# A change to a kernel

A Trainium2 kernel in raw Bass. Each change is traced through the code before it is run; then its result is given, and at the end why.

## The inputs

From the reference program:

~~~python
D_MODEL = 1024
BATCH = 1
SEQ = 256
DEPTH = 1
HEAD_DIM = 64
FOX_HEADS = 8
NSA_HEADS = 8
NSA_GROUPS = 2
NSA_HPG = NSA_HEADS // NSA_GROUPS
BRANCH_WIDTH = 512
N_BRANCH = 2
N_NSA_BRANCH = 3
ROPE_DIM = HEAD_DIM // 4
ROPE_THETA = 500000.0
Q_BLOCK = 128
CMP_LEN = 32
CMP_STRIDE = 16
CMP_HIDDEN = 2 * HEAD_DIM
SLC_LEN = 64
SLC_TOP = 16
WINDOW = 512
FORGET_BIAS_INIT = 4.0
FORCED_SCORE = 1e9
NEG_INF = -1e30
PEER_HEADS = 8
N_KEYS = 128
N_EXPERTS = N_KEYS * N_KEYS
PEER_QDIM = 256
PEER_TOPK = 16
PEER_CHUNK = 128
RMS_EPS = 1e-6
KV_WIDTH = NSA_GROUPS * HEAD_DIM
IN_SPLITS = (BRANCH_WIDTH, BRANCH_WIDTH, BRANCH_WIDTH, FOX_HEADS, BRANCH_WIDTH,
             KV_WIDTH, KV_WIDTH, KV_WIDTH, KV_WIDTH, KV_WIDTH, KV_WIDTH,
             NSA_HEADS * N_NSA_BRANCH, N_BRANCH * D_MODEL)
D_IN = sum(IN_SPLITS)
DELTA_HEAD_DIM = 128
DELTA_WIDTH = D_MODEL // 2
N_DELTA_HEADS = DELTA_WIDTH // DELTA_HEAD_DIM
SHORT_CONV = 5
CHUNK = 64
POOL_WINDOWS = (2, 4, 8, 16)
def setup_inputs(seed=0):
    out = dict(first_inputs(seed))
    for name, value in second_inputs(seed + 1).items():
        if name != "x":
            out[name + "_2"] = value
    return out
def setup_inputs(seed=0):
    import zlib
    import numpy as np
    out = dict(_drawn_inputs(seed))
    spreads = {}
    factors = {'norm_mix': 4.918,
     'fox_f_bias': 16.986,
     'nsa_cmp_pos': 7.747,
     'norm_ffn': 17.191,
     'norm_mix_w_2': 3.113,
     'head_norm_w_2': 5.809,
     'pool_scale_2': 4.03,
     'norm_ffn_w_2': 4.252,
     'norm_final_w_2': 8.081}
    for name, (base, spread) in spreads.items():
        noise = np.random.default_rng([zlib.crc32(name.encode()), seed]).standard_normal(out[name].shape)
        drawn = base * np.exp(spread * noise) if base else spread * noise
        out[name] = __import__('jax').numpy.asarray(drawn.astype(out[name].dtype))
    for name, factor in factors.items():
        out[name] = (out[name] * factor).astype(out[name].dtype)
    return out
~~~

## The kernel

This version passes the check below. Parts that the changes do not touch are left out, as marked.

~~~python
import concourse.bass as bass
from concourse import mybir
from contextlib import ExitStack
F32 = mybir.dt.float32
F32R = mybir.dt.float32r
U32 = mybir.dt.uint32
ALU = mybir.AluOpType
ACT = mybir.ActivationFunctionType
AX = mybir.AxisListType
P = 128
D = 1024
KB = D // P
S = 256
NT = S // P
HW = 1024
PW = 2048
BANK = 512
DH = 64
HEADS = 8
NCMP, CMP_LEN, CMP_STRIDE = 15, 32, 16
TOPK = 16
NKEYS = 128
NEXP, CAP = 16, 32
EPS = 1e-6
NEG = -1e30
SCALE = DH ** -0.5
RING1, RING2, RING3 = 4, 8, 16
# ... lines 28 to 34 left out
class Carve:
    def __init__(self, tile):
        self.tile, self.at = tile, 0
    def __call__(self, *shape):
        n = 1
        for x in shape:
            n *= x
        part = self.tile[:, self.at:self.at + n]
        self.at += n
        names = "abcd"[:len(shape)]
        if len(shape) > 1:
            part = part.rearrange(f"p ({' '.join(names)}) -> p {' '.join(names)}", **dict(zip(names, shape)))
        return part
# ... lines 48 to 53 left out
    def issue(self, sync, g, src, turn=0):
# ... lines 55 to 59 left out
def build_kernel(nc, A, out):
    ctx = ExitStack()
    with ctx:
        def sb(stack, name, shape, dt=F32):
            return stack.enter_context(nc.sbuf_tensor(name, shape, dt))
        stage_sems = []
        def lasting_sem(name):
            return ctx.enter_context(nc.semaphore(name))
# ... lines 68 to 75 left out
        ident = sb(ctx, "ident", [P, P])
# ... lines 77 to 79 left out
        ps = ctx.enter_context(nc.psum_tensor("ps", [P, 8, BANK], F32))
        arena = sb(ctx, "arena", [P, NKEYS * S])
# ... lines 82 to 88 left out
        def link(eng, name, s):
            old = links.get(name)
            links[name] = Link(eng, s, old.n if old else 0)
            return links[name]
        class T:
            pass
        T.nc, T.A, T.ctx, T.sb, T.sem, T.link, T.ps = nc, A, ctx, sb, sem, link, ps
        T.chain_act, T.chain_dve = chain_act, chain_dve
        T.ident, T.h, T.gains, T.ss = ident, h, gains, ss
        T.out, T.arena = out, arena
        T.ring1, T.ring2_sems, T.ring3_sems = ring1, ring2_sems, ring3_sems
        def stream1(g):
            return A["stream1"][g]
        T.stream1 = stream1
        def stream2(g):
            return A["stream2"][g]
        T.stream2 = stream2
# ... lines 106 to 119 left out
        T.hT_stack = ExitStack()
        T.hT = sb(T.hT_stack, "hT", [P, KB, S])
        T.split_stack = ExitStack()
# ... lines 123 to 127 left out
        T.hT = sb(ctx, "hT2", [P, KB, S])
# ... lines 129 to 131 left out
    T.parts = r("h_parts", (2, KB, S))
    T.w_parts = r("w_parts", (2, 2, HW))
def front(T, name, gain, ring, g0, groups, small, refill, xs=None):
    nc, ps, hT, h, ss = T.nc, T.ps, T.hT, T.h, T.ss
# ... lines 136 to 143 left out
    stack = ExitStack()
# ... lines 145 to 148 left out
        for mode, pieces, dst, func in groups:
# ... lines 150 to 162 left out
    with nc.Block() as block:
# ... lines 164 to 167 left out
        def _(act):
# ... lines 169 to 189 left out
            def body(group, p, n, i):
                mode, dst, func = group
# ... lines 192 to 201 left out
        def _(dve):
# ... lines 203 to 209 left out
            def split_low(u, i):
                dve.wait_ge(w_high, i * 8 + (u + 1))
                high, low = parts_of(u)
# ... lines 213 to 227 left out
        def _(pe):
# ... lines 229 to 239 left out
            def body(group, p, n, i):
                mode, bank = group[0], n % 4
                pe.wait_ge(bank_free, i * 4 + (KB + n - 3))
                for half in range(2):
# ... lines 244 to 256 left out
                    if per == 2:
                        ring.arrived(pe, g, i * 2)
                        w = raw(2 * n + half)
                        for t in range(NT):
                            at = t * S + half * P
# ... lines 262 to 278 left out
FQ, FK, NQ, KSL, KWN, KC, VC, MERGE = 0, 4, 8, 12, 14, 16, 17, 18
# ... lines 280 to 285 left out
def mixer1(T):
    nc, A, ps, sem = T.nc, T.A, T.ps, T.sem
    stack = ExitStack()
    sb = lambda name, shape: T.sb(stack, name, shape)
    h, hT, ident, ring = T.h, T.hT, T.ident, T.ring1
# ... lines 291 to 303 left out
    loads = [(small_w[:, :, :], "small_w"), (tables[:, :, :], "tables"), (tables_cmp[:, :, :], "tables_cmp"),
# ... lines 305 to 348 left out
    def gate_split_low(pool, u):
        pool.wait_ge(gate_high, u + 1)
        high, low = gate_parts(u)
# ... lines 352 to 364 left out
    def gate_keep(act, pair):
        act.wait_ge(gate_done, 2 * pair + 2)
        at = MERGE + 2 * pair
        nc.scalar.activation(proj[:, at:at + 2, :].rearrange("p b s -> p (b s)"), ps[:, 7, :], ACT.Copy).then_inc(gate_kept, 1)
    with nc.Block() as block:
# ... lines 370 to 378 left out
        def _(pe):
# ... lines 380 to 385 left out
            def compress(i):
# ... lines 387 to 389 left out
                for ll in range(8):
                    for grp in range(2):
                        lo, at = DH * grp, 64 * grp + 32 * (ll % 2)
# ... lines 393 to 415 left out
            for j in range(2):
                pe.wait_ge(hsum_ready, j + 1)
                for grp in range(2):
                    for par in range(2):
                        at = 64 * grp + 32 * par
# ... lines 421 to 507 left out
FOX, CMP, SLC, WIN = range(4)
def attention(T, stack, proj, vtok, gates, clog, kcmp, vcmp, causal, mask_cmp, sel8,
              gate_split_high, gate_split_low, gate_unit, gate_keep):
    nc, A, ps, sem = T.nc, T.A, T.ps, T.sem
# ... lines 512 to 531 left out
    with nc.Block() as block:
# ... lines 533 to 541 left out
        def _(pe):
# ... lines 543 to 545 left out
            def score(n):
# ... lines 547 to 550 left out
                rows = slice(t * P, (t + 1) * P)
                for hp in range(2):
                    pair = 2 * hg + hp
                    halves = [(par, slice(DH * par, DH * (par + 1)), 2 * pair + par, sc(n)[:, par, hp, 0:w]) for par in range(2)]
# ... lines 555 to 566 left out
            def transposes(n):
# ... lines 568 to 572 left out
                for q in range(4):
                    for b in range(blocks):
                        cols = slice(0, NCMP) if kind == CMP else slice(b * P, (b + 1) * P)
                        rows = NCMP if kind == CMP else P
                        at = ps[0:rows, 4 + q // 2, (q % 2) * S + b * P:(q % 2) * S + (b + 1) * P]
                        last = nc.tensor.transpose(at, lg[:, n % LB, q, cols], T.ident[:, :])
                last.then_inc(pt_ps, 1)
            def values(n):
# ... lines 581 to 587 left out
                rows = NCMP if kind == CMP else P
# ... lines 589 to 635 left out
        def _(act):
# ... lines 637 to 644 left out
            def evacuate(n):
# ... lines 646 to 649 left out
                rows, blocks = (NCMP, 1) if kind == CMP else (P, t + 1)
                src = ps[0:rows, 4:6, :].rearrange("p c (q b s) -> p (c q) b s", q=2, b=2)[:, :, 0:blocks, :]
# ... lines 652 to 674 left out
    h, ident = T.h, T.ident
    with nc.Block() as block:
# ... lines 677 to 681 left out
        def _(pe):
# ... lines 683 to 695 left out
            for c in range(8):
# ... lines 697 to 699 left out
                for t in range(NT):
                    at = t * S + (c % 2) * P
# ... lines 702 to 727 left out
def peer(T):
    nc, A, ps, sem, ring = T.nc, T.A, T.ps, T.sem, T.ring1
    h, hT, ident, ss = T.h, T.hT, T.ident, T.ss
    arena = T.arena
    stack = ExitStack()
# ... lines 733 to 751 left out
    spare = T.sb(stack, "peer_slot", [P, 2 * D])
# ... lines 753 to 770 left out
    with nc.Block() as block:
# ... lines 772 to 793 left out
        def _(pe):
# ... lines 795 to 817 left out
            def scores(hd):
# ... lines 819 to 821 left out
                for t in range(NT):
                    for c in range(2):
                        at = (2 * t + c) * NKEYS
# ... lines 825 to 897 left out
        def _(dve):
# ... lines 899 to 905 left out
            def split_low(u):
                dve.wait_ge(w_high, u + 1)
                high, low = parts_of(u)
# ... lines 909 to 935 left out
            def pairs(u):
# ... lines 937 to 952 left out
            def experts_of(u):
                full = [P, 2, TOPK, TOPK]
# ... lines 955 to 1022 left out
            for t in range(NT):
                nc.vector.tensor_tensor(h[:, t, :], h[:, t, :], ps[:, 4 + 2 * t:6 + 2 * t, :].rearrange("p b d -> p (b d)"),
                                        ALU.add).then_inc(peer_res, 1)
# ... lines 1026 to 1028 left out
def norm_tokens(T, name, sync_extra):
    nc, A, ps, sem, h, ss = T.nc, T.A, T.ps, T.sem, T.h, T.ss
    stack = ExitStack()
# ... lines 1032 to 1035 left out
    with nc.Block() as block:
# ... lines 1037 to 1048 left out
        def _(dve):
            link = T.link(dve, "dve", T.chain_dve)
            dve.wait_ge(squares, NT)
            nc.vector.tensor_scalar(ss[:, 2:4], ss[:, 0:2], 1.0 / D, EPS, ALU.mult, ALU.add).then_inc(mean, 1)
# ... lines 1053 to 1070 left out
DHEADS, DK, CH = 4, 128, 64
NU = NT * 2 * DHEADS
# ... lines 1073 to 1075 left out
LEVELS = 6
def second_block(T):
    nc, A, ps, sem = T.nc, T.A, T.ps, T.sem
    h, hT, ident = T.h, T.hT, T.ident
    ring = T.ring2 = Ring(T.arena[:, 0:RING2 * PW].rearrange("p (n c) -> p n c", n=RING2), RING2, *T.ring2_sems)
    high = T.arena[:, RING2 * PW:]
    T.expert_ring = ExpertRing(T.arena, *T.ring3_sems)
# ... lines 1083 to 1086 left out
    stack = ExitStack()
    sb = lambda name, *shape: T.sb(stack, name, [P, *shape])
    high_c = Carve(high)
    utok = high_c(2, NT, 256)
    pool_m = high_c(NT, 4, S)
    qkv = high_c(12, S)
    more = Carve(high[:, 8192:])
    vT = more(DHEADS, S)
    xs = more(NT, D)
# ... lines 1096 to 1102 stand in the diff
    ab_w = sb("ab_w", KB, 16)
    pool_w = sb("pool_w", 4, P)
    pool_scale = sb("pool_scale", 4)
    head_norm = sb("head_norm", 1)
# ... lines 1107 to 1113 stand in the diff
    c2 = sem("second_consts")
    def refill(sync):
        for dst, name in loads:
            sync.dma_start(dst, A[name]).then_inc(c2, 16)
        for g in range(RING2, G2_EXP):
            ring.issue(sync, g, T.stream2(g))
    def small(pe, done):
        pe.wait_ge(c2, 16 * len(loads))
        for t in range(NT):
# ... lines 1123 to 1132 left out
    T.low = T.sb(stack, "low", [P, 4 * PW])
# ... lines 1134 to 1140 left out
    qkT = qk_high(2, DHEADS, S)
    part = lambda i: (qkT[:, i, :, :], qkT[:, i, :, :], vT[:, :, :])[i] if i < 2 else vT[:, :, :]
    abr = sb("abr", 6, NT, 2, DHEADS)
    beta, g_ = abr[:, 4, :, :, :], abr[:, 5, :, :, :]
# ... lines 1145 to 1147 left out
    pool_ps, pool_sb, pool2_ps, g_in, g_exp, al_exp, a_in = (sem(f"pl_{n}") for n in ("ps", "sb", "ps2", "g_in", "g_exp", "al_exp", "a_in"))
    with nc.Block() as block:
        @block.scalar
        def _(act):
            link = T.link(act, "act", T.chain_act)
            for b in range(8):
                nc.scalar.activation(part(b // 4)[:, b % 4, :], qkv[:, b, :], ACT.Copy, scale=conv_w[:, b, 2:3]).then_inc(centre, 1)
# ... lines 1155 to 1159 left out
            nc.scalar.activation(abr[:, 0, :, :, :], ab[:, :, :, 0, :], ACT.Copy).then_inc(a_in, 1)
            nc.scalar.activation(beta, ab[:, :, :, 1, :], ACT.Sigmoid).then_inc(ab_in, 1)
# ... lines 1162 to 1171 left out
            nc.scalar.activation(a_log[:, :], a_log[:, :], ACT.Exp).then_inc(al_exp, 1)
# ... lines 1173 to 1175 left out
            for n, b in enumerate((2, 3, 0, 1)):
                act.wait_ge(kv_ps, n + 1)
                nc.scalar.activation(tok2[:, b // 2, b % 2, :, :], ps[:, 4 + b, :].rearrange("p (h d) -> p h d", h=DHEADS),
                                     ACT.Copy).then_inc(kv_sb, 1)
            act.wait_ge(pool_ps, 4)
            nc.scalar.activation(dp[:, :, :].rearrange("p g s -> p (g s)"), ps[:, 0:2, :].rearrange("p b c -> p (b c)"),
                                 ACT.Copy).then_inc(pool_sb, 1)
# ... lines 1183 to 1186 left out
        def _(dve):
# ... lines 1188 to 1203 left out
            nc.vector.tensor_tensor(abr[:, 0, :, :, :], abr[:, 0, :, :, :], dtb, ALU.add).then_inc(g_in, 1)
# ... lines 1205 to 1210 left out
            nc.vector.tensor_scalar(rs[:, :], ps[:, 0, 0:16], EPS, None, ALU.add).then_inc(ss_sb, 1)
# ... lines 1212 to 1214 left out
            for i in range(2):
                nc.vector.tensor_tensor(diag[:, 8 * i:8 * i + 8, :], ident[:, :].unsqueeze(1).broadcast_to([P, 8, P]),
                                        rs[:, 8 * i:8 * i + 8].unsqueeze(2).broadcast_to([P, 8, P]), ALU.mult).then_inc(diag_ready, 1)
# ... lines 1218 to 1228 left out
        def _(pe):
            for b in range(DHEADS):
                pe.wait_ge(taps_ready, b + 1)
                for n, tap in enumerate((2, 0, 1, 3, 4)):
                    off = tap - 2
                    lo, hi = max(0, -off), min(S, S - off)
                    at = (b % 2) * S
# ... lines 1236 to 1252 left out
            for b in (2, 3, 0, 1):
                if b == 0:
                    pe.wait_ge(kv_ready, 4)
                src = (qkT[:, 1, :, :], vT[:, :, :])[b // 2]
                for hd in range(DHEADS):
                    last = nc.tensor.transpose(ps[:, 4 + b, hd * P:(hd + 1) * P], src[:, hd, (b % 2) * P:(b % 2 + 1) * P], ident[:, :])
                last.then_inc(kv_ps, 1)
            for i in range(4):
                for t in range(NT):
                    last = nc.tensor.matmul(ps[:, i // 2, (i % 2) * S:(i % 2 + 1) * S], utok[:, i // 2, t, (i % 2) * P:(i % 2 + 1) * P],
                                            pool_m[:, t, i, :], start=(t == 0), stop=(t == NT - 1))
                last.then_inc(pool_ps, 1)
            pe.wait_ge(pool_sb, 1)
# ... lines 1266 to 1318 stand in the diff
        def _(pool):
# ... lines 1320 to 1372 stand in the diff
    with nc.Block() as block:
        @block.gpsimd
        def _(pool):
            for n in range(STEPS):
                lev, b = n // 4, n % 4
                if n >= 2:
# ... lines 1379 to 1385 stand in the diff
                    nc.gpsimd.tensor_tensor(grp(kdec, g), tok2[:, 0, g // 2, :, :],
                                            scal[:, 2, 4 * g:4 * g + 4].unsqueeze(2).broadcast_to([P, 4, P]), ALU.mult)
        @block.tensor
        def _(pe):
            def inner(n):
                lev, b = n // 4, n % 4
                pe.wait_ge(alt_ready, n + 1)
                if n >= 2:
                    if n - 2 < 4:
                        pe.wait_ge(x_done, xs_after(n - 2))
                    else:
                        pe.wait_ge(p_sb, n - 5)
# ... lines 1398 to 1405 stand in the diff
                if lev == 0:
                    return
                pe.wait_ge(p_sb, n - 3)
# ... lines 1409 to 1417 stand in the diff
                if n + 1 < STEPS:
                    inner(n + 1)
                outer(n)
        @block.scalar
        def _(act):
            for n in range(4, STEPS):
# ... lines 1424 to 1452 stand in the diff
    wu_ps, w_sb, u_sb, v_ps, v_sb, s_ps, s_sb, o_ps, o_sb, o_sum, on_sq, on_ps, on_ms, on_rt, on_r, o_ready = (sem(f"scan_{n}") for n in (
        "wu_ps", "w_sb", "u_sb", "v_ps", "v_sb", "s_ps", "s_sb", "o_ps", "o_sb", "o_sum", "on_sq", "on_ps", "on_ms", "on_rt", "on_r", "o_ready"))
    on_diag, on_bc = sem("scan_on_diag"), sem("scan_on_bc")
    orn = T.sb(stack, "orn", [P, 8])
    odiag = kb_[:, 0:8, :]
    steps = [(st, d) for st in range(4) for d in range(2)]
    def place(st, d):
        c = st if d == 0 else 3 - st
        t, lo = c // 2, CH * (c % 2)
        return c, (2 * t + d) * 4, slice(lo, lo + CH), t, c % 2
    with nc.Block() as block:
        @block.tensor
        def _(pe):
# ... lines 1466 to 1476 stand in the diff
                    pe.wait_ge(u_sb, b)
            pe.wait_ge(w_sb, 4)
            for st in range(4):
                both = [(2 * st + d, d, *place(st, d)) for d in range(2)]
                if st:
                    pe.wait_ge(s_sb, 2 * st)
                    for q in range(4):
                        for n, d, c, u0, cols, t, half in both:
# ... lines 1485 to 1487 left out
                pe.wait_ge(v_sb, 2 * st + 2)
                if st < 3:
                    for q in range(4):
                        for n, d, c, u0, cols, t, half in both:
                            last = nc.tensor.matmul(ps[:, 6 + d, q * P:(q + 1) * P], kdec[cols, u0 + q, :], vnew[cols, d, q, :], start=True, stop=True)
                            if q == 3:
                                last.then_inc(s_ps, 1)
                if st:
                    pe.wait_ge(o_sb, 2 * st)
                for q in range(4):
                    dst = [ps[:, 4 + d, q * CH:(q + 1) * CH] for d in range(2)]
                    if st:
# ... lines 1500 to 1506 stand in the diff
            for hd in range(DHEADS):
                for t in range(NT):
                    last = nc.tensor.matmul(ps[:, 0, hd * NT + t:hd * NT + t + 1], od[:, 1, hd, t * P:(t + 1) * P], ones[:, 0:1],
                                            start=True, stop=True)
            last.then_inc(on_ps, 1)
            for b in range(2):
                pe.wait_ge(on_diag, b + 1)
                nc.tensor.matmul(ps[:, 2 + b, :], ones[:, :], odiag[:, 4 * b:4 * b + 4, :].rearrange("p a c -> p (a c)"),
                                 start=True, stop=True).then_inc(on_bc, 1)
        @block.vector
        def _(dve):
# ... lines 1518 to 1524 stand in the diff
                for n, d, c, u0, cols, t, half in both:
                    if st:
                        dve.wait_ge(v_ps, n - 1)
                        dve.wait_ge(o_ps, n - 1)
                        nc.vector.tensor_tensor(vnew[cols, d, :, :], u_[cols, u0:u0 + 4, :], bank4(2 + d)[cols], ALU.subtract).then_inc(v_sb, 1)
                    else:
                        nc.vector.tensor_copy(vnew[cols, d, :, :], u_[cols, u0:u0 + 4, :]).then_inc(v_sb, 1)
                for n, d, c, u0, cols, t, half in both:
# ... lines 1533 to 1535 left out
                    if st == 0:
                        nc.vector.tensor_copy(state[:, d, :, :], bank4(6 + d)).then_inc(s_sb, 1)
# ... lines 1538 to 1549 left out
            nc.vector.tensor_scalar(orn[:, :], ps[:, 0, 0:8], 1.0 / DK, EPS, ALU.mult, ALU.add).then_inc(on_ms, 1)
            link(nc.vector.scalar_tensor_tensor(o, o, head_norm[:, 0:1], z[:, :, :], ALU.mult, ALU.mult))
            dve.wait_ge(on_rt, 1)
            link(nc.vector.reciprocal(orn[:, :], orn[:, :]))
            for b in range(2):
                nc.vector.tensor_tensor(odiag[:, 4 * b:4 * b + 4, :], ident[:, :].unsqueeze(1).broadcast_to([P, 4, P]),
                                        orn[:, 4 * b:4 * b + 4].unsqueeze(2).broadcast_to([P, 4, P]), ALU.mult).then_inc(on_diag, 1)
            for b in range(2):
                dve.wait_ge(on_bc, b + 1)
                nc.vector.tensor_tensor(oT[:, 2 * b:2 * b + 2, :], o[:, 2 * b:2 * b + 2, :], ps[:, 2 + b, :].rearrange("p (a s) -> p a s", a=2),
                                        ALU.mult).then_inc(o_ready, 1)
        @block.scalar
# ... lines 1562 to 1568 stand in the diff
                nc.scalar.activation(od[:, d, :, c * CH:(c + 1) * CH], ps[:, 4 + d, 0:S].rearrange("p (h s) -> p h s", h=4),
                                     ACT.Copy).then_inc(o_sb, 1)
            act.wait_ge(on_ms, 1)
            nc.scalar.activation(orn[:, :], orn[:, :], ACT.Sqrt).then_inc(on_rt, 1)
    res2 = sem("res2")
    with nc.Block() as block:
        @block.sync
        def _(sync):
            for i in range(RING2):
                sync.wait_ge(ring.used, G2_EXP - RING2 + i + 1)
# ... lines 1579 to 1590 left out
        def _(dve):
            for c in range(4):
                dve.wait_ge(ring.used, G2_OUT + c + 1)
                x = h[:, :, 256 * c:256 * (c + 1)]
                nc.vector.tensor_tensor(x, x, ps[:, c, :].rearrange("p (t c) -> p t c", t=NT), ALU.add).then_inc(res2, 1)
    stack.close()
    experts(T)
def experts(T):
    nc, A, ps, sem = T.nc, T.A, T.ps, T.sem
    h, hT, ident, ring = T.h, T.hT, T.ident, T.expert_ring
# ... lines 1601 to 1610 left out
    stack = ExitStack()
    sb = lambda name, *shape: T.sb(stack, name, [P, *shape])
    router_w, ones, iota_s, tokid = sb("router_w", KB, NEXP), sb("ones2", P), sb("iota_s", S), sb("tokid", NT)
    probs, st = sb("probs", NT, NEXP), sb("st", 3, NT)
# ... lines 1615 to 1618 left out
    cols = sb("cols", 2, NEXP)
    xe = sb("xe", KB, CAP)
    og = sb("og", S)
    loads = [(router_w[:, :, :], "router_w"), (ones[:, :], "ones"), (iota_s[:, :], "iota_s"), (tokid[:, :], "tokid")]
    c3 = sem("expert_consts")
    def refill(sync):
        for dst, name in loads:
            sync.dma_start(dst, A[name]).then_inc(c3, 16)
        for i in range(RING2, RING3):
            sync.dma_start(ring.piece(i), A["experts_in"][0, i // KB, i % KB]).then_inc(ring.loaded[i], 16)
    def small(pe, done):
        pe.wait_ge(c3, 16 * len(loads))
# ... lines 1631 to 1639 left out
    with nc.Block() as block:
        @block.vector
        def _(dve):
# ... lines 1643 to 1645 left out
            nc.vector.tensor_tensor(probs[:, :, :], lgt, st[:, 0, :].unsqueeze(2).broadcast_to([P, NT, NEXP]), ALU.subtract).then_inc(ex_sub, 1)
# ... lines 1647 to 1649 left out
            nc.vector.tensor_tensor(probs[:, :, :], probs[:, :, :], st[:, 2, :].unsqueeze(2).broadcast_to([P, NT, NEXP]), ALU.mult).then_inc(ex_p, 1)
# ... lines 1651 to 1663 left out
            nc.vector.tensor_tensor(diag[:, :, :], place_f[:, :].unsqueeze(1).broadcast_to([NEXP, NEXP, CAP]),
                                    ident[0:NEXP, 0:NEXP].unsqueeze(2).broadcast_to([NEXP, NEXP, CAP]), ALU.mult).then_inc(rep_ready, 1)
# ... lines 1666 to 1673 left out
        def _(act):
            act.wait_ge(ex_sub, 1)
            nc.scalar.activation(probs[:, :, :], probs[:, :, :], ACT.Exp).then_inc(ex_exp, 1)
            nc.scalar.activation(xs_parts[:, 0, :, :], xs[:, :, :], ACT.Copy).then_inc(xs_high, 1)
# ... lines 1678 to 1714 left out
    with nc.Block() as block:
        @block.sync
        def _(sync):
            def load(q, pair):
# ... lines 1719 to 1721 left out
                src = A["experts_in"][e, r // KB, r % KB] if r < 2 * KB else A["experts_down"][e, r - 2 * KB]
# ... lines 1723 to 1779 left out
        def _(act):
# ... lines 1781 to 1800 left out
            nc.scalar.activation(h[:, 1, :], gained, ACT.Copy, scale=ss[:, 3:4]).then_inc(o_normed[1], 1)
        @block.vector
        def _(dve):
# ... lines 1804 to 1815 left out
            for half in range(2):
                for t in range(NT):
                    cols_h = slice(half * BANK, (half + 1) * BANK)
                    dve.wait_ge(out_ps, 2 * half + t + 1)
                    nc.vector.tensor_tensor(h[:, t, cols_h], h[:, t, cols_h], ps[:, 2 * t + half, :], ALU.add).then_inc(h_ready, 1)
            dve.wait_ge(o_squares, 4)
            link(nc.vector.tensor_tensor(ss[:, 0:2], ssq[:, 0:2], ssq[:, 2:4], ALU.add))
            nc.vector.tensor_scalar(ss[:, 2:4], ss[:, 0:2], 1.0 / D, EPS, ALU.mult, ALU.add).then_inc(o_mean, 1)
# ... lines 1824 to 1837 left out
def host_arrays(inputs):
# ... lines 1839 to 1848 left out
    cols = lambda g: g.reshape(KB, P).T
# ... lines 1850 to 1855 left out
    parts, at = {}, 0
# ... lines 1857 to 1895 left out
    out["a_log"] = np.broadcast_to(np.concatenate([f["a_log_fwd_2"][0], f["a_log_bwd_2"][0]]), (P, 8))
    out["dt_bias"] = np.broadcast_to(np.concatenate([f["dt_bias_fwd_2"][0], f["dt_bias_bwd_2"][0]]), (P, 8))
    out["router_w"] = f["router_w_2"][0].reshape(KB, P, NEXP).transpose(1, 0, 2)
    out["experts_in"] = np.stack([f["expert_w_gate_2"][0].reshape(NEXP, KB, P, PW), f["expert_w_up_2"][0].reshape(NEXP, KB, P, PW)], axis=1)
    out["experts_down"] = (f["expert_w_down_2"][0].reshape(NEXP, 4, 4, P, 2, BANK).transpose(0, 4, 2, 3, 1, 5)
                           .reshape(NEXP, KB, P, PW))
    out["ones"] = np.ones((P, P), f32)
    out["iota_s"] = np.broadcast_to(np.arange(S, dtype=f32), (P, S))
# ... lines 1904 to 1918 stand in the diff
        lo = win // 2
        for t in range(S):
            a, b = max(t - lo, 0), min(t + win - lo, S)
            pm[a:b, n, t] = f32(1.0) / f32(b - a)
            pm[t, n, t] -= 1.0
    out["pool_m"] = pm.reshape(NT, P, 4, S).transpose(1, 0, 2, 3)
    def tables(positions):
        inv = np.power(f32(500000.0), -np.arange(0, 16, 2, dtype=f32) / f32(16))
# ... lines 1927 to 1932 left out
        return np.stack([cos, sin], axis=1)
# ... lines 1934 to 1952 left out
def kernel(**inputs):
# ... lines 1954 to 1958 left out
    A = {name: nc.dram_tensor(f"in_{name}", a.shape, mybir.dt.from_np(a.dtype), kind="ExternalInput").ap()
# ... lines 1960 to 1964 left out
~~~

## The check

Each version is built for the chip and then run in the instruction-level simulator with its race detector on. The run must end, and the outputs must be finite and agree with the reference within bounds. A version can fail by a data race, a semaphore race, a deadlock, NaN or inf, wrong values, a read of memory that it has not written, or a refusal by the build. The simulator fills memory that was never written with NaN and refuses most reads of bytes that still belong to an earlier tile. The race detector takes semaphore waits and drains, with what follows from them, as order. Queue order serves between TensorE's matmuls and transposes, except in the row-tile case below; on another engine it does not order a compute instruction's write after an earlier compute instruction's read, whatever the distance. It also counts as data races, when nothing orders them, two engines on one PSUM bank and 32-partition quadrant, reads included; two matmuls from different row tiles of one tiling mode into one bank and quadrant; and two Pool instructions in which different Q7 cores both read or both write the same 16 partitions, the cores being counted from each operand's start partition. A wait on an engine's compute instruction covers its earlier compute instructions. Most reads of SBUF or PSUM bytes last written under another tensor's name are refused, padding included.

## Change 1, to the kernel above

~~~diff
--- before.py
+++ after.py
@@ -1096,7 +1096,8 @@
     dp = more(4, S)
     z = more(DHEADS, S)
     oT = more(KB, S)
-    masks = sb("masks", 2, LEVELS + 1, P)
+    masks = sb("masks", 2, LEVELS, CH)
+    inc, inc_own, decay_mask, eye_own = sb("inc", 2, P), sb("inc_own", 2, CH), sb("decay_mask", 2, CH), sb("eye_own", CH)
     same_chunk = sb("same_chunk", P)
     ones = sb("ones", P)
     conv_w = sb("conv_w", 12, 5)
@@ -1107,7 +1108,8 @@
     a_log = sb("a_log", 8)
     dt_bias = sb("dt_bias", 8)
     tok2 = sb("tok2", 2, NT, DHEADS, P)
-    loads = [(pool_m, "pool_m"), (masks[:, :, :, :], "masks"), (same_chunk[:, :], "same_chunk"), (ones[:, :], "ones"),
+    loads = [(pool_m, "pool_m"), (masks[:, :, :, :], "masks"), (inc[:, :, :], "inc"), (inc_own[:, :, :], "inc_own"),
+             (decay_mask[:, :, :], "decay_mask"), (eye_own[:, :], "eye_own"), (same_chunk[:, :], "same_chunk"), (ones[:, :], "ones"),
              (conv_w[:, :, :], "conv_w"), (ab_w[:, :, :], "ab_w"), (pool_w[:, :, :], "pool_w"),
              (pool_scale[:, :], "pool_scale"), (head_norm[:, :], "head_norm"), (a_log[:, :], "a_log"),
              (dt_bias[:, :], "dt_bias")]
@@ -1266,53 +1268,64 @@
             for i in range(4):
                 last = nc.tensor.matmul(ps[:, 2 + i // 2, (i % 2) * S:(i % 2 + 1) * S], pool_w[:, i, :], dp[:, i, :], start=True, stop=True)
             last.then_inc(pool2_ps, 1)
-    delta(T, stack, z, oT, masks, same_chunk, ones, head_norm, tok2, qkT, beta, g_)
-def delta(T, stack, z, oT, masks, same_chunk, ones, head_norm, tok2, qkT, beta, g_):
+    delta(T, stack, z, oT, masks, inc, inc_own, decay_mask, eye_own, same_chunk, ones, head_norm, tok2, qkT, beta, g_)
+def delta(T, stack, z, oT, masks, inc, inc_own, decay_mask, eye_own, same_chunk, ones, head_norm, tok2, qkT, beta, g_):
     nc, A, ps, sem = T.nc, T.A, T.ps, T.sem
     h, ident, ring = T.h, T.ident, T.ring2
     low_c = Carve(T.low[:, :])
     high_c = Carve(T.arena[:, RING2 * PW:])
     kb_, vb, kdec, qdec = (low_c(NU, P) for _ in range(4))
-    at, qkm, eg = (high_c(NU, P) for _ in range(3))
-    x_, xT = eg, high_c(NU, P)
-    gbc, bbc = kb_, vb
+    by_unit = lambda: high_c(2, NT, DHEADS, CH)
+    at, qkm, x_, xT = (by_unit() for _ in range(4))
+    eg_at = high_c.at
+    eg = high_c(2, 2, NT, DHEADS * CH)
+    src = Carve(T.low[:, :])
+    g_src, b_src = src(2, NT, DHEADS, CH), src(2, NT, DHEADS, CH)
     scal = T.sb(stack, "scal", [P, 6, NU])
     egl = T.sb(stack, "egl", [P, NT, 2, 2, DHEADS])
     grp = lambda x, b: x[:, 4 * b:4 * b + 4, :]
+    own = lambda x, b: x[:, b % 2, b // 2, :, :]
     bank4 = lambda b: ps[:, b, :].rearrange("p (h c) -> p h c", h=DHEADS)
-    inc = lambda d: masks[:, d, LEVELS, :]
-    names = ("bc_ready", "cum_ps", "scal_sb", "scal_exp", "row_ps", "eg_ready", "d2_in", "d2_ready", "brow_used", "kq_ps", "at_ready",
-             "egl_ready", "mats_ready")
-    bc_ready, cum_ps, scal_sb, scal_exp, row_ps, eg_ready, d2_in, d2_ready, brow_used, kq_ps, at_ready, egl_ready, mats_ready = (
+    bank_own = lambda b: ps[:, b, 0:DHEADS * CH].rearrange("p (h c) -> p h c", h=DHEADS)
+    halves = [slice(0, CH), slice(CH, P)]
+    side = lambda x, d: x[:, d, :, :, :].rearrange("p t h c -> p (t h c)")
+    names = ("src_ready", "cum_ps", "scal_sb", "scal_exp", "row_ps", "eg_ready", "d2_in", "d2_ready", "brow_ps", "kq_ps",
+             "egl_ready")
+    src_ready, cum_ps, scal_sb, scal_exp, row_ps, eg_ready, d2_in, d2_ready, brow_ps, kq_ps, egl_ready = (
         sem(f"dl_{n}") for n in names)
     all_units = lambda x: x.rearrange("p t d h -> p (t d h)")
     with nc.Block() as block:
         @block.vector
         def _(dve):
             link = T.link(dve, "dve", T.chain_dve)
-            nc.vector.tensor_copy(gbc, all_units(g_).unsqueeze(2).broadcast_to([P, NU, P])).then_inc(bc_ready, 1)
-            nc.vector.tensor_copy(bbc, all_units(beta).unsqueeze(2).broadcast_to([P, NU, P])).then_inc(bc_ready, 1)
+            full = [P, NT, DHEADS, CH]
+            for d in range(2):
+                nc.vector.tensor_tensor(g_src[:, d, :, :, :], g_[:, :, d, :].unsqueeze(3).broadcast_to(full),
+                                        inc_own[:, d, :].unsqueeze(1).unsqueeze(1).broadcast_to(full), ALU.mult).then_inc(src_ready, 1)
             dve.wait_ge(cum_ps, 1)
-            link(nc.vector.tensor_copy(scal[:, 0:2, :].rearrange("p a u -> p (a u)"), ps[:, 0, 0:2 * NU]))
+            link(nc.vector.tensor_copy(scal[:, 0:2, :].rearrange("p a u -> p (a u)"), ps[:, 6, 0:2 * NU]))
             nc.vector.tensor_tensor(scal[:, 2, :], scal[:, 1, :], scal[:, 0, :], ALU.subtract).then_inc(scal_sb, 1)
-            for b in range(4):
-                dve.wait_ge(row_ps, b + 1)
-                dve.wait_ge(eg_ready, b + 1)
-                for u in range(4 * b, 4 * b + 4):
-                    last = nc.vector.tensor_scalar(qkm[:, u, :], ps[:, b, (u % 4) * P:(u % 4 + 1) * P], scal[:, 0, u:u + 1], 0.0,
-                                                   ALU.subtract, ALU.min)
-                last.then_inc(d2_in, 1)
-            for b in range(4):
-                dve.wait_ge(d2_ready, b + 1)
-                dve.wait_ge(row_ps, 4 + b + 1)
-                nc.vector.tensor_tensor(grp(at, b), grp(qkm, b), bank4(4 + b), ALU.mult).then_inc(brow_used, 1)
-            dve.wait_ge(brow_used, 4)
-            for b in range(4):
-                dve.wait_ge(kq_ps, 2 * (b // 2) + 1)
-                nc.vector.tensor_tensor(grp(at, b), grp(at, b), bank4(b // 2), ALU.mult).then_inc(at_ready, 1)
-                dve.wait_ge(kq_ps, 2 * (b // 2) + 2)
-                link(nc.vector.tensor_tensor(grp(qkm, b), grp(qkm, b), bank4(2 + b // 2), ALU.mult))
-                nc.vector.tensor_tensor(grp(qkm, b), grp(qkm, b), inc(b % 2).unsqueeze(1).broadcast_to([P, 4, P]), ALU.mult)
+            for d in range(2):
+                nc.vector.tensor_tensor(b_src[:, d, :, :, :], beta[:, :, d, :].unsqueeze(3).broadcast_to(full),
+                                        eye_own[:, :].unsqueeze(1).unsqueeze(1).broadcast_to(full), ALU.mult).then_inc(src_ready, 1)
+            cum = scal[:, 0, :].rearrange("p (t d h) -> p t d h", t=NT, d=2)
+            for d in range(2):
+                dve.wait_ge(row_ps, d + 1)
+                link(nc.vector.tensor_tensor(qkm[:, d, :, :, :], ps[:, 4 + d, :].rearrange("p (t h c) -> p t h c", t=NT, h=DHEADS),
+                                             cum[:, :, d, :].unsqueeze(3).broadcast_to(full), ALU.subtract))
+                rows = qkm[:, d, :, :, :].rearrange("p t h c -> p (t h) c")
+                nc.vector.scalar_tensor_tensor(rows, rows, 0.0, decay_mask[:, d, :].unsqueeze(1).broadcast_to([P, NT * DHEADS, CH]),
+                                               ALU.min, ALU.add).then_inc(d2_in, 1)
+            for d in range(2):
+                dve.wait_ge(d2_ready, d + 1)
+                dve.wait_ge(brow_ps, d + 1)
+                link(nc.vector.tensor_tensor(side(at, d), side(qkm, d), ps[:, 6 + d, :], ALU.mult))
+            dve.wait_ge(kq_ps, 1)
+            pairs = ps[:, 4:6, :].rearrange("p t (h a c) -> p t h a c", h=DHEADS, a=2)
+            for d in range(2):
+                for t in range(NT):
+                    nc.vector.tensor_tensor(at[:, d, t, :, :], at[:, d, t, :, :], pairs[:, t, :, 1, :], ALU.mult)
+                    nc.vector.tensor_tensor(qkm[:, d, t, :, :], qkm[:, d, t, :, :], pairs[:, t, :, 0, :], ALU.mult)
             dve.wait_ge(scal_exp, 2)
             link(nc.vector.tensor_tensor(scal[:, 3, :], scal[:, 4, :], all_units(beta), ALU.mult))
         @block.gpsimd
@@ -1320,53 +1333,55 @@
             pool.wait_ge(eg_ready, 4)
             for d in range(2):
                 for t in range(NT):
-                    u = (2 * t + d) * 4
                     col = 63 if d == 0 else 0
-                    ends = eg[:, u:u + 4, :].rearrange("p h (c s) -> p c h s", c=2)[:, :, :, col]
+                    ends = eg[:, :, d, t, :].rearrange("p c (h s) -> p c h s", h=DHEADS)[:, :, :, col]
                     last = nc.gpsimd.tensor_copy(egl[:, t, d, :, :], ends)
             last.then_inc(egl_ready, 1)
             for b in range(4):
-                nc.gpsimd.tensor_tensor(grp(qdec, b), qkT[:, 0, :, (b // 2) * P:(b // 2 + 1) * P], grp(eg, b), ALU.mult)
+                rows = eg[:, :, b % 2, b // 2, :].rearrange("p c (h s) -> p h c s", h=DHEADS)
+                cols = slice((b // 2) * P, (b // 2 + 1) * P)
+                nc.gpsimd.tensor_tensor(grp(qdec, b).rearrange("p h (c s) -> p h c s", c=2),
+                                        qkT[:, 0, :, cols].rearrange("p h (c s) -> p h c s", c=2), rows, ALU.mult)
         @block.scalar
         def _(act):
-            for b in range(4):
-                act.wait_ge(row_ps, b + 1)
-                nc.scalar.activation(grp(eg, b), bank4(b), ACT.Exp).then_inc(eg_ready, 1)
+            for d in range(2):
+                act.wait_ge(d2_in, d + 1)
+                nc.scalar.activation(side(qkm, d), side(qkm, d), ACT.Exp).then_inc(d2_ready, 1)
+            for n in range(4):
+                act.wait_ge(row_ps, 2 + n + 1)
+                nc.scalar.activation(eg[:, n // 2, n % 2, :, :].rearrange("p t s -> p (t s)"), ps[:, n, :], ACT.Exp).then_inc(eg_ready, 1)
             act.wait_ge(scal_sb, 1)
             nc.scalar.activation(scal[:, 2, :], scal[:, 2, :], ACT.Exp).then_inc(scal_exp, 1)
             nc.scalar.activation(scal[:, 4, :], scal[:, 0, :], ACT.Exp).then_inc(scal_exp, 1)
-            for b in range(4):
-                act.wait_ge(d2_in, b + 1)
-                nc.scalar.activation(grp(qkm, b), grp(qkm, b), ACT.Exp).then_inc(d2_ready, 1)
         @block.tensor
         def _(pe):
             for t in range(NT):
                 for d in range(2):
                     u = (2 * t + d) * 4
-                    nc.tensor.matmul(ps[:, 0, u:u + 4], inc(d), g_[:, t, d, :], start=True, stop=True)
-            nc.tensor.matmul(ps[:, 0, NU:2 * NU], same_chunk[:, :], all_units(g_), start=True, stop=True).then_inc(cum_ps, 1)
-            pe.wait_ge(bc_ready, 2)
+                    nc.tensor.matmul(ps[:, 6, u:u + 4], inc[:, d, :], g_[:, t, d, :], start=True, stop=True)
+            nc.tensor.matmul(ps[:, 6, NU:2 * NU], same_chunk[:, :], all_units(g_), start=True, stop=True).then_inc(cum_ps, 1)
+            for d in range(2):
+                pe.wait_ge(src_ready, d + 1)
+                nc.tensor.matmul(ps[:, 4 + d, :], same_chunk[:, :], side(g_src, d), start=True, stop=True).then_inc(row_ps, 1)
+            for d in range(2):
+                for ch, rows in enumerate(halves):
+                    nc.tensor.matmul(ps[:, 2 * ch + d, :], ones[rows, :], side(g_src, d)[rows], start=True, stop=True).then_inc(row_ps, 1)
             pe.wait_ge(scal_sb, 1)
-            for b in range(4):
-                for u in range(4 * b, 4 * b + 4):
-                    last = nc.tensor.matmul(ps[:, b, (u % 4) * P:(u % 4 + 1) * P], gbc[:, u, :], inc(b % 2), start=True, stop=True)
-                last.then_inc(row_ps, 1)
-            for b in range(4):
-                for u in range(4 * b, 4 * b + 4):
-                    last = nc.tensor.matmul(ps[:, 4 + b, (u % 4) * P:(u % 4 + 1) * P], bbc[:, u, :], ident[:, :], start=True, stop=True)
-                last.then_inc(row_ps, 1)
-            pe.wait_ge(d2_in, 4)
+            for d in range(2):
+                pe.wait_ge(src_ready, 2 + d + 1)
+                nc.tensor.matmul(ps[:, 6 + d, :], same_chunk[:, :], side(b_src, d), start=True, stop=True).then_inc(brow_ps, 1)
+            pe.wait_ge(d2_in, 2)
             for t in range(NT):
-                for c in range(2):
-                    for hd in range(DHEADS):
-                        cols = slice(t * P, (t + 1) * P)
-                        last = nc.tensor.matmul(ps[:, 2 * c + t, hd * P:(hd + 1) * P], qkT[:, 1, hd, cols], qkT[:, 1 - c, hd, cols],
-                                                start=True, stop=True)
-                    last.then_inc(kq_ps, 1)
+                for hd in range(DHEADS):
+                    for ch, rows in enumerate(halves):
+                        cols = slice(t * P + ch * CH, t * P + (ch + 1) * CH)
+                        last = nc.tensor.matmul(ps[rows, 4 + t, hd * P:(hd + 1) * P].rearrange("p (a c) -> p a c", a=2), qkT[:, 1, hd, cols],
+                                                qkT[:, 0:2, hd, cols], start=True, stop=True)
+            last.then_inc(kq_ps, 1)
     spare = T.arena[:, RING2 * PW + 8192 + 1024:]
-    low_tri, low_p = (spare[:, 1024 * i:1024 * (i + 1)].rearrange("p (a d) -> p a d", a=8) for i in range(2))
-    alt = lambda n: low_tri[:, 4 * (n % 2):4 * (n % 2) + 4, :]
-    pb = lambda n: low_p[:, 4 * (n % 2):4 * (n % 2) + 4, :]
+    low_tri, low_p = (spare[:, 512 * i:512 * (i + 1)].rearrange("p (a h c) -> p a h c", a=2, h=DHEADS) for i in range(2))
+    alt = lambda n: low_tri[:, n % 2, :, :]
+    pb = lambda n: low_p[:, n % 2, :, :]
     alt_ready, p_ps, p_sb, xx_ps, x_done = (sem(f"inv_{n}") for n in ("alt", "p_ps", "p_sb", "xx_ps", "x_done"))
     STEPS = 4 * LEVELS
     xs_after = lambda n: 2 * (n + 1) - max(0, n + 5 - STEPS)
@@ -1379,7 +1394,7 @@
                     pool.wait_ge(p_ps, n - 1)
                 if 2 <= n < 6:
                     pool.wait_ge(x_done, xs_after(n - 2))
-                nc.gpsimd.tensor_tensor(alt(n), grp(at, b), masks[:, b % 2, lev, :].unsqueeze(1).broadcast_to([P, 4, P]),
+                nc.gpsimd.tensor_tensor(alt(n), own(at, b), masks[:, b % 2, lev, :].unsqueeze(1).broadcast_to([P, 4, CH]),
                                         ALU.mult).then_inc(alt_ready, 1)
                 if 12 <= n < 16:
                     g = n - 12
@@ -1398,8 +1413,9 @@
                 if lev:
                     pe.wait_ge(x_done, xs_after(n - 4))
                 for q in range(4):
-                    rhs = grp(x_, b)[:, q, :] if lev else ident[:, :]
-                    last = nc.tensor.matmul(ps[:, n % 2, q * P:(q + 1) * P], alt(n)[:, q, :], rhs, start=True, stop=True)
+                    for rows in halves:
+                        rhs = own(x_, b)[rows, q, :] if lev else eye_own[rows, :]
+                        last = nc.tensor.matmul(ps[rows, n % 2, q * CH:(q + 1) * CH], alt(n)[rows, q, :], rhs, start=True, stop=True)
                 last.then_inc(p_ps, 1)
             def outer(n):
                 lev, b = n // 4, n % 4
@@ -1409,9 +1425,13 @@
                 if n - 2 >= 4:
                     pe.wait_ge(x_done, xs_after(n - 2))
                 for q in range(4 if lev < LEVELS - 1 else 0):
-                    last = nc.tensor.matmul(ps[:, 2 + 2 * (n % 2), q * P:(q + 1) * P], grp(xT, b)[:, q, :], pb(n)[:, q, :], start=True, stop=True)
+                    for rows in halves:
+                        last = nc.tensor.matmul(ps[rows, 2 + 2 * (n % 2), q * CH:(q + 1) * CH], own(xT, b)[rows, q, :], pb(n)[rows, q, :],
+                                                start=True, stop=True)
                 for q in range(4):
-                    last = nc.tensor.matmul(ps[:, 3 + 2 * (n % 2), q * P:(q + 1) * P], pb(n)[:, q, :], grp(xT, b)[:, q, :], start=True, stop=True)
+                    for rows in halves:
+                        last = nc.tensor.matmul(ps[rows, 3 + 2 * (n % 2), q * CH:(q + 1) * CH], pb(n)[rows, q, :], own(xT, b)[rows, q, :],
+                                                start=True, stop=True)
                 last.then_inc(xx_ps, 1)
             inner(0)
             for n in range(STEPS):
@@ -1424,29 +1444,30 @@
                 act.wait_ge(p_ps, n + 1)
                 if n >= 6:
                     act.wait_ge(xx_ps, n - 5)
-                nc.scalar.activation(pb(n), bank4(n % 2), ACT.Copy).then_inc(p_sb, 1)
+                nc.scalar.activation(pb(n), bank_own(n % 2), ACT.Copy).then_inc(p_sb, 1)
         @block.vector
         def _(dve):
-            eye = ident[:, :].unsqueeze(1).broadcast_to([P, 4, P])
+            eye = eye_own[:, :].unsqueeze(1).broadcast_to([P, 4, CH])
             for n in range(STEPS):
                 lev, b = n // 4, n % 4
                 if lev == 0:
                     dve.wait_ge(p_ps, n + 1)
-                    nc.vector.tensor_tensor(grp(x_, b), eye, bank4(n % 2), ALU.subtract).then_inc(x_done, 1)
+                    nc.vector.tensor_tensor(own(x_, b), eye, bank_own(n % 2), ALU.subtract).then_inc(x_done, 1)
                     dve.wait_ge(alt_ready, n + 1)
-                    nc.vector.tensor_tensor(grp(xT, b), eye, alt(n), ALU.subtract).then_inc(x_done, 1)
+                    nc.vector.tensor_tensor(own(xT, b), eye, alt(n), ALU.subtract).then_inc(x_done, 1)
                 else:
                     dve.wait_ge(xx_ps, n - 3)
                     dve.wait_ge(x_done, xs_after(n - 4))
                     if lev < LEVELS - 1:
-                        nc.vector.tensor_tensor(grp(x_, b), grp(x_, b), bank4(2 + 2 * (n % 2)), ALU.subtract).then_inc(x_done, 1)
-                    nc.vector.tensor_tensor(grp(xT, b), grp(xT, b), bank4(3 + 2 * (n % 2)), ALU.subtract).then_inc(x_done, 1)
+                        nc.vector.tensor_tensor(own(x_, b), own(x_, b), bank_own(2 + 2 * (n % 2)), ALU.subtract).then_inc(x_done, 1)
+                    nc.vector.tensor_tensor(own(xT, b), own(xT, b), bank_own(3 + 2 * (n % 2)), ALU.subtract).then_inc(x_done, 1)
                 if 8 <= n < 16:
                     g = n % 4
                     dst, src, by = ((kb_, tok2[:, 0], scal[:, 3, :]), (vb, tok2[:, 1], all_units(beta)))[n // 4 - 2]
                     nc.vector.tensor_tensor(grp(dst, g), src[:, g // 2, :, :],
                                             by[:, 4 * g:4 * g + 4].unsqueeze(2).broadcast_to([P, 4, P]), ALU.mult)
-    wT, u_ = at, x_
+    later = Carve(T.arena[:, RING2 * PW + eg_at:])
+    wT, u_ = later(NU, P), later(NU, P)
     vnew = tok2[:, 0, :, :, :]
     state = tok2[:, 1, :, :, :]
     od = Carve(T.arena[:, RING2 * PW + 8192:])(2, DHEADS, S)
@@ -1466,11 +1487,15 @@
             for b in range(4):
                 for q in range(4):
                     u = 4 * b + q
-                    last = nc.tensor.matmul(ps[:, 2 * (b % 2), q * P:(q + 1) * P], kb_[:, u, :], xT[:, u, :], start=True, stop=True)
+                    for ch, rows in enumerate(halves):
+                        last = nc.tensor.matmul(ps[:, 3 * (b % 2) + ch, q * CH:(q + 1) * CH], kb_[rows, u, :], own(xT, b)[rows, q, :],
+                                                start=True, stop=True)
                 last.then_inc(wu_ps, 1)
                 for q in range(4):
                     u = 4 * b + q
-                    last = nc.tensor.matmul(ps[:, 2 * (b % 2) + 1, q * P:(q + 1) * P], xT[:, u, :], vb[:, u, :], start=True, stop=True)
+                    for rows in halves:
+                        last = nc.tensor.matmul(ps[rows, 3 * (b % 2) + 2, q * P:(q + 1) * P], own(xT, b)[rows, q, :], vb[rows, u, :],
+                                                start=True, stop=True)
                 last.then_inc(wu_ps, 1)
                 if b >= 1:
                     pe.wait_ge(w_sb, b)
@@ -1500,7 +1525,7 @@
                         for n, d, c, u0, cols, t, half in both:
                             nc.tensor.matmul(dst[d], state[:, d, q, :], qdec[:, u0 + q, cols], start=True, stop=False)
                     for n, d, c, u0, cols, t, half in both:
-                        last = nc.tensor.matmul(dst[d], vnew[cols, d, q, :], qkm[cols, u0 + q, cols], start=(st == 0), stop=True)
+                        last = nc.tensor.matmul(dst[d], vnew[cols, d, q, :], qkm[cols, d, t, q, :], start=(st == 0), stop=True)
                         if q == 3:
                             last.then_inc(o_ps, 1)
             pe.wait_ge(on_sq, 1)
@@ -1518,7 +1543,7 @@
             link = T.link(dve, "dve", T.chain_dve)
             for b in range(4):
                 dve.wait_ge(wu_ps, 2 * b + 2)
-                nc.vector.tensor_copy(grp(u_, b), bank4(2 * (b % 2) + 1)).then_inc(u_sb, 1)
+                nc.vector.tensor_copy(grp(u_, b), bank4(3 * (b % 2) + 2)).then_inc(u_sb, 1)
             dve.wait_ge(u_sb, 4)
             for st in range(4):
                 both = [(2 * st + d, d, *place(st, d)) for d in range(2)]
@@ -1562,7 +1587,8 @@
         def _(act):
             for b in range(4):
                 act.wait_ge(wu_ps, 2 * b + 1)
-                nc.scalar.activation(grp(wT, b), bank4(2 * (b % 2)), ACT.Copy).then_inc(w_sb, 1)
+                both = ps[:, 3 * (b % 2):3 * (b % 2) + 2, 0:DHEADS * CH].rearrange("p a (h c) -> p h a c", h=DHEADS)
+                nc.scalar.activation(grp(wT, b).rearrange("p h (a c) -> p h a c", a=2), both, ACT.Copy).then_inc(w_sb, 1)
             for n, (st, d) in enumerate(steps):
                 c, u0, cols, t, half = place(st, d)
                 act.wait_ge(o_ps, n + 1)
@@ -1904,15 +1930,20 @@
     out["tokid"] = np.arange(S, dtype=f32).reshape(NT, P).T
     i = np.arange(P)
     chunk = i[:, None] // CH == i[None, :] // CH
-    masks = np.zeros((P, 2, LEVELS + 1, P), f32)
+    own = i[:, None] // CH * CH + np.arange(CH)[None, :]
+    narrow = lambda m: np.take_along_axis(m.astype(f32), own, axis=1)
+    masks = np.zeros((P, 2, LEVELS, CH), f32)
     for lev in range(LEVELS):
         b = 1 << lev
         pair = i[:, None] // (2 * b) == i[None, :] // (2 * b)
         m = pair & ((i[:, None] // b) % 2 == 0) & ((i[None, :] // b) % 2 == 1)
-        masks[:, 0, lev], masks[:, 1, lev] = m, m.T
-    masks[:, 0, LEVELS] = chunk & (i[:, None] <= i[None, :])
-    masks[:, 1, LEVELS] = chunk & (i[:, None] >= i[None, :])
+        masks[:, 0, lev], masks[:, 1, lev] = narrow(m), narrow(m.T)
     out["masks"] = masks
+    inc = np.stack([chunk & (i[:, None] <= i[None, :]), chunk & (i[:, None] >= i[None, :])], axis=1)
+    out["inc"] = inc
+    out["inc_own"] = np.stack([narrow(inc[:, d]) for d in range(2)], axis=1)
+    out["decay_mask"] = np.where(out["inc_own"] > 0, 0.0, NEG)
+    out["eye_own"] = narrow(np.eye(P))
     out["same_chunk"] = chunk.astype(f32)
     pm = np.zeros((S, 4, S), f32)
     for n, win in enumerate((2, 4, 8, 16)):
~~~

### Trace

1. Hunks in order.
 - `masks` becomes [P,2,6,64]; new tensors `inc`, `inc_own`, `decay_mask`, `eye_own`.
 - `loads` gains four DMAs on `second_consts`.
 - `delta`: `at, qkm, x_, xT` become [2,NT,4,64] per partition and `eg` becomes [2,2,NT,256]; `g_src, b_src` lie in `T.low`. DVE, Pool, ACT and PE streams of the first block are rewritten over banks 0 to 7, with `src_ready`, `row_ps`, `d2_in`, `d2_ready`, `brow_ps`, `kq_ps`, `eg_ready`.
 - Inverse block: `alt`, `pb` halve, and matmuls run per half of the partitions (banks 0 to 5).
 - Scan block: `wT, u_` move to `eg_at`; wu banks become 0,1,2 and 3,4,5; `qkm` is indexed per chunk.
 - Host: narrowed masks and new constants.

2. Space and host arrays. `masks` fell from 2*7*128*4 = 7168 bytes to 3072; the additions are 1024 + 512 + 512 + 256 = 2304, so 5376 in all, a shrink. `out["inc"]` is a stack of booleans and `decay_mask` a float64 array. Whether these are cast to float32 before `mybir.dt.from_np(a.dtype)` is decided by left-out lines around `host_arrays` and `kernel`; nothing printed settles it, so no finding rests on it. The wait `pe.wait_ge(c2, 16 * len(loads))` follows the longer list by itself.

3. Arena layout. `high_c` places four pieces of 2*2*4*64 = 1024 words at 0, 1024, 2048, 3072, so `eg_at` = 4096; `eg` is 2*2*2*256 = 2048 words, ending at 6144. `later` puts `wT` at 4096 to 6144 and `u_` at 6144 to 8192, while `od` starts at 8192. `eg` is last used by Pool for `egl` and `qdec` in the first block, and `wT` is written two blocks later. `xT` (3072 to 4096) and `qkm` (1024 to 2048) survive for the scan. `g_src` and `b_src` take words 0 to 2048 of `low`, the place of `kb_`, which DVE writes only in the inverse block; `qdec` sits at 6144. No overlap with a live reader.

4. First block, banks 6 and 4/5. The cumulative sums go to `ps[:, 6, ...]`, DVE copies them and raises `scal_sb`; PE does `pe.wait_ge(scal_sb, 1)` before the brow matmul writes banks 6 and 7. Row sums go to `ps[:, 4 + d, :]`, the first two `row_ps` increments; DVE waits `row_ps, d + 1` and reads bank 4 then 5, in the same order as PE wrote. The later kq matmuls into 4 and 5 follow `pe.wait_ge(d2_in, 2)`, which comes after both DVE reads. These four banks are ordered.

5. Same block, banks 0 to 3. PE:
 `for d in range(2): for ch, rows in enumerate(halves): nc.tensor.matmul(ps[:, 2 * ch + d, :], ones[rows, :], ...).then_inc(row_ps, 1)`.
 With `row_ps` at 2 after step 4's pair, by hand:
 - d=0, ch=0: bank 0, count 3.
 - d=0, ch=1: bank 2, count 4.
 - d=1, ch=0: bank 1, count 5.
 - d=1, ch=1: bank 3, count 6.
 Different row tiles (rows 0-63 and 64-127) hit different banks, so no row-tile clash arises here.

6. The reader. ACT: `for n in range(4): act.wait_ge(row_ps, 2 + n + 1)` then reads `ps[:, n, :]` into `eg[:, n // 2, n % 2, ...]`.
 - n=0: count 3, bank 0: written. Good.
 - n=1: count 4, bank 1: bank 1 is the matmul that makes the count 5. Not covered.
 - n=2: count 5, bank 2: written at 4. Good.
 - n=3: count 6, bank 3. Good.
 Is the index perhaps different? `eg` is [ch, d], n // 2 = ch and n % 2 = d, bank 2*ch+d = n: the values belong there, only the order of increments is d-major while the reader counts ch-major.

7. Does another wait order the bank 1 matmul before ACT's n=1 read? ACT's earlier waits are `d2_in` 1 and 2. DVE reaches `d2_in` 2 after `row_ps` 2, `cum_ps` and its own work; it has no wait on `row_ps` above 2 before that. `brow_ps`, which would follow the bank 1 matmul on PE, is waited on by DVE only after `d2_ready`, and ACT does not wait on anything from that point before n=1. So PE's write of bank 1 and ACT's read of bank 1 are unordered on every schedule. The overlapping accesses also meet in one bank and quadrants; the PSUM page of the Trainium skill says a TensorE write and a ScalarE read there at once raise PSUM_COLLISION and can return wrong data.

8. Could timing make it harmless? In practice DVE's work before `d2_in` 2 may let PE finish first, so the values could be right, but for this pair the check counts order only from waits and drains, with what follows from them, and a wait for 4 covers the increment to 4 and earlier instructions, not the one to 5.

9. The kq pass: lhsT is 64 columns of `qkT[:, 1, hd, cols]`, rhs `qkT[:, 0:2, hd, cols]`, 128 output columns on partitions 0-63 or 64-127; a=0 holds k.q and a=1 k.k, and DVE multiplies `at` by a=1 and `qkm` by a=0. K is 128 for both, so these are column tiles, on separate quadrants. Masked exponents are min(x,0) + (-1e30), whose exp is 0, finite.

10. Inverse block. Inner writes `ps[rows, n % 2, ...]` from `alt(n)[rows]` and `own(x_, b)[rows]`: row half and output half coincide, so two row tiles never share a quadrant. Outer does the same in banks 2 to 5. The semaphore counts are unchanged. At n=4, inner waits `x_done` for `x_` of n=0, as earlier.

11. Scan block. For b=0 the banks are 0,1 (w) and 2 (u); for b=1 they are 3,4 and 5; b=2 reuses 0,1,2 after `w_sb` and `u_sb` at 1. The w halves go to separate banks per row tile; u to matching halves. At the end `w_sb` 4 frees bank 4, and `v_sb` 2 follows DVE's `u_sb` 4, freeing bank 5 before `o_ps` writes. ACT gathers banks 3*(b%2) and the next into `wT` as h, a, c. `qkm[cols, d, t, q, :]` matches K = 64 of `vnew[cols]`. Closed.

12. Weighing. The certain fault is the unordered pair of step 6: the PE write of bank 1 against ACT's n=1 read, present on every schedule. The unseen dtype cast of `inc` is only a lesser doubt about the build. The forecast is a data race in the first block of `delta`.

Verdict before the run: it fails with a data race (chance of passing: 4 in 100).

### Result

The version failed with a data race.

~~~text
PsumBankConflict: PSUM bank conflict (core 0): Activation READ(ps) and the earlier PE WRITE(ps) both use PSUM bank 1, partitions 0-31, and nothing orders them: the earlier instruction is PE instruction #3031 and engine Activation is only synchronized with PE instructions through #3030.
Prior Instruction I-8211 :  PE Matmult out=[dt.float32@ps_set+512:[[4096, 128], [1, 512]]] in=[dt.float32@low_set+512:[[8192, 64], [1, 512]], dt.float32@ones_set:[[128, 64], [1, 128]]] start_tensor_calc=True stop_tensor_calc=True tile_size=(64, 128) tile_position=(0, 0)  update:S[dl_row_ps]++1
Current Instruction I-8190 : ACT Activation wait:S[dl_row_ps]>=4 out=[dt.float32@arena_set+20992:[[32768, 128], [1, 512]]] in=[dt.float32@ps_set+512:[[4096, 128], [1, 512]], 0, 1, 0] func=ActivationFunctionType.Exp  update:S[dl_eg_ready]++1
~~~

## Trying a fix

Step 6 found this fault. PE instruction #3031, reading `ones` from partition 64's successor-free lower half at `tile_position=(0, 0)`, is its d=1, ch=0 matmul into bank 1; ACT's `dl_row_ps>=4` reaches only #3030. Issuing the matmuls in bank order cures every count.

~~~diff
--- before.py
+++ after.py
@@ -1364,6 +1364,6 @@
                 pe.wait_ge(src_ready, d + 1)
                 nc.tensor.matmul(ps[:, 4 + d, :], same_chunk[:, :], side(g_src, d), start=True, stop=True).then_inc(row_ps, 1)
-            for d in range(2):
-                for ch, rows in enumerate(halves):
+            for ch, rows in enumerate(halves):
+                for d in range(2):
                     nc.tensor.matmul(ps[:, 2 * ch + d, :], ones[rows, :], side(g_src, d)[rows], start=True, stop=True).then_inc(row_ps, 1)
             pe.wait_ge(scal_sb, 1)
~~~

Banks 0, 1, 2 and 3 now bring `row_ps` to 3, 4, 5 and 6, exactly what ACT waits for at n = 0 to 3. Both `g_src` sides were already awaited, the total stays 6, and each bank still has one row tile. No space changes. What remains is a fault the race hid, perhaps in values or the half-partition matmuls of the later blocks; their banks and counts trace clean, so passing is likely. Chance of passing: 88 in 100.

The patched version passed the check.

The run confirms that bank-ordered issue removes the race in the simulator; the patched version was not run on a chip. The patch cures the fault at its source with the same number of matmuls, increments and waits, giving up no part of the change. One phrase of the cause is false: "partition 64's successor-free lower half". For ch=0, `rows` is `slice(0, CH)`, so #3031 reads `ones` on partitions 0 to 63, with 64 rows.

## Why change 1 failed

The deciding rule, in the stated check and in the message, is that a wait covers an instruction and those before it, not the next one. Before the change, PE wrote and ACT read the row banks in one order of `b`, with `row_ps` at `b + 1`.

The missing order is real on a chip too: besides the collision, an early read could take stale bytes. DVE's work before `d2_in` 2 may hide it (not run).

The trace in hindsight. Steps 5 to 7 decided it: the bank order set against the counts, then the search for another wait that could cover bank 1. One clause is too wide: step 3 says that DVE writes `kb_` only in the inverse block, but `odiag = kb_[:, 0:8, :]` has DVE write it again in the scan block; that is later still, so the finding of step 3 stands. Step 8 is a timing guess and was not run. Step 2 left the dtype of `out["inc"]` and `decay_mask` to left-out lines; the patched version keeps those host arrays and passes, which settles that doubt for the check.

To carry over. When one semaphore counts several writes, list the bank or buffer behind each count in issue order and set it beside what the reader takes at each wait; where a count falls short, look for another wait that orders the pair; a correct bank-to-buffer mapping does not show that the loops run in the same order.
